# A change to a kernel

A Trainium2 kernel in Tile for eight cores. Each change is traced through the code before it is run; then its result is given, and at the end why.

## The inputs

From the reference program:

~~~python
D_MODEL = 1024
BATCH = 1
SEQ = 512
DEPTH = 1
CHUNK = 64
Q_BLOCK = 128
PLE_DIM = 256
D_MIX = D_MODEL
D_ATTN = D_MIX // 2
D_CONV = D_MIX - D_ATTN
N_HEADS_A = 4
HEAD_DIM_V = D_ATTN // N_HEADS_A
HEAD_DIM_QK = HEAD_DIM_V // 2
CONV_WIDTH = 3
N_IN_PARTS = 8
D_IN = 4 * D_ATTN + 4 * D_CONV
EPS = 1e-6
SUBLN_EPS = 1e-5
DEPTH_2 = 2
N_A_LAYERS = DEPTH_2 // 2
N_B_LAYERS = DEPTH_2 - N_A_LAYERS
CHUNK_2 = 128
A_WIDTH = 2 * D_MODEL
A_GROUPS = 8
A_GROUP_CH = A_WIDTH // A_GROUPS
HEAD_DIM = 64
N_Q_HEADS = D_MODEL // HEAD_DIM
N_KV_HEADS = 4
Q_PER_KV = N_Q_HEADS // N_KV_HEADS
B_WIDTH = N_Q_HEADS * HEAD_DIM
KV_WIDTH = N_KV_HEADS * HEAD_DIM
WINDOW = 128
BLOCK = 128
_drawn_inputs = setup_float32
def setup_float32(seed=0):
    out = dict(first_inputs(seed))
    for name, value in second_inputs(seed + 1).items():
        if name != "x":
            out[name + "_2"] = value
    return out
def setup_float32(seed=0):
    import zlib
    import numpy as np
    out = dict(_drawn_inputs(seed))
    spreads = {}
    factors = {'lambda_k1': 2.773,
     'lambda_q2': 2.922,
     'subln_gain': 13.305,
     'post_norm_gain': 8.912,
     'ple_norm_gain': 17.183,
     'a_ln_g_2': 17.826,
     'a_ln_b_2': 42.163,
     'a_b_s_2': 4.994,
     'a_pre_g_2': 2.682,
     'a_post_g_2': 4.545,
     'kv_norm_g_2': 3.906,
     'b_sinks_2': 30.096,
     'b_pre_g_2': 4.098,
     'b_post_g_2': 17.644}
    for name, (base, spread) in spreads.items():
        noise = np.random.default_rng([zlib.crc32(name.encode()), seed]).standard_normal(out[name].shape)
        drawn = base * np.exp(spread * noise) if base else spread * noise
        out[name] = __import__('jax').numpy.asarray(drawn.astype(out[name].dtype))
    for name, factor in factors.items():
        out[name] = (out[name] * factor).astype(out[name].dtype)
    return out
def setup_inputs():
    return {k: jnp.asarray(v).astype(jnp.bfloat16) for k, v in setup_float32(0).items()}
~~~

## The kernel

This version passes the check below. Parts that the changes do not touch are left out, as marked.

~~~python
# ... lines 1 to 6 stand in the diff
F32 = mybir.dt.float32
AF = mybir.ActivationFunctionType
OP = mybir.AluOpType
AX = mybir.AxisListType
NEG = -1.0e30
ALL = ("core_a", "core_b", "hbm")
def input_shard_spec():
    return {
        "conv_w": (None, None, ALL),
        "a_w_s_2": (None, ALL, None, None),
        "a_b_s_2": (None, ALL, None),
# ... lines 18 to 24 stand in the diff
             gv="h8", vall="h8", kall="b8", vn="v2", pw="v2", hxb="c8", x1b="c8", h2="c8", kl="sg", vl="zs", h3r="f8b",
             gu0="f0", gu1="f1", th0="f2", th1="f4", su0="f5", su1="f7b", zt0="f3", zt1="f7")
def _tables():
    bf = ml_dtypes.bfloat16
    t = np.arange(128)[:, None]
    s = np.arange(128)[None, :]
# ... lines 31 to 38 left out
    hi = np.zeros((128, 8, 192), np.float32)
# ... lines 40 to 54 left out
def kernel(tc, ins, outs):
    nc = tc.nc
    V, S, G, T, SY = nc.vector, nc.scalar, nc.gpsimd, nc.tensor, nc.sync
    out = outs[0]
    RG = [list(range(8))]
    pid = nc.partition_id()
# ... lines 61 to 67 left out
    ET = mybir.EngineType
    def bc_in(ap, n):
        return ap.unsqueeze(2).to_broadcast([ap.shape[0], ap.shape[1], n])
    def bc_mid(ap, n):
        return ap.unsqueeze(1).to_broadcast([ap.shape[0], n, ap.shape[1]])
    pair = np.tile(np.eye(64, dtype=np.float32), (2, 2))
    pair_d = nc.inline_tensor(pair, name="tab_pair")
    with tc.manual_schedule(engines={ET.PE, ET.Activation, ET.DVE, ET.Pool, ET.SP}), tc.sbuf_pool(name="w", bufs=1) as wp, tc.sbuf_pool(name="a", bufs=1) as ap_, \
            tc.sbuf_pool(name="r", bufs=2) as rp, tc.psum_pool(name="ps", bufs=8) as pp:
        def ps(dt=F32, name="bank"):
            return pp.tile([128, 512 if dt == F32 else 1024], dt, name=name, tag="b")
        def at(shape, dt, name, tag=None):
            return ap_.tile(shape, dt, name=name, tag=tag or SHARE.get(name, name))
        xt = at([128, 4, 1024], BF, "xt")
        xd = ins["x"][0].rearrange("(t p) d -> p t d", p=128)
        ident = at([128, 128], BF, "ident")
# ... lines 84 to 88 left out
        S.dma_start(out=ident[:], in_=eye_d[:, :])
        S.dma_start(out=gr1[0:8, :], in_=ins["pre_norm_gain"][0].rearrange("(k p) -> k p", p=128))
        S.dma_start(out=gr1[8:11, 64:128], in_=ins["conv_w"][0])
# ... lines 92 to 94 left out
        def wdma(out, in_, after=None, lim=3):
            d = SY.dma_start(out=out, in_=in_)
            for t in ([after] if after is not None else []) + ([sent[-lim]] if len(sent) >= lim else []):
                tc.add_manual_dep(d.ins, t.ins.name, SYNC, reason="weight pacing")
            sent.append(d)
        def wload(name, shape, src, n=1, tag=None, dst=None, after=None, lim=3, lo=0, hi=None):
            w = dst if dst is not None else wp.tile(shape, BF, name=name, tag=tag or name)
            step = shape[1] // n
            for i in range(lo, n if hi is None else hi):
                wdma(w[:, i * step:(i + 1) * step, :], src[:, i * step:(i + 1) * step, :], after=after if i == lo else None, lim=lim)
            return w
# ... lines 106 to 110 left out
        qa = at([66, 512], HF, "qa")
        ka = at([66, 512], HF, "ka")
# ... lines 113 to 119 left out
        SY.dma_start(out=wA[:, :, 384:512],
                     in_=wid[:, bass.ds((pid // 2) * 128 + 1024, 128)].rearrange("(k p) c -> p k c", p=128))
        SY.dma_start(out=corr[:], in_=corr_d[bass.ds(pid, 1), :, :].rearrange("o p s -> (o p) s"))
        SY.dma_start(out=ka[64:66, :], in_=alibi_d[bass.ds(pid, 1), :, :].rearrange("o p s -> (o p) s"))
        for col, base in ((4, 2048), (5, 3584)):
            wa_col(col, base)
        SY.dma_start(out=xo[:], in_=ins["x"][0][bass.ds(pid * 64, 64), :])
        SY.dma_start(out=po[:], in_=ins["p"][0, 0][bass.ds(pid * 64, 64), :])
        w1 = wp.tile([128, 8, 1024], BF, name="w1", tag="w1")
        w_oa = w1[:, 0:4, :]
        w_ple = w1[:, 4:6, :]
        wload("w_za", [128, 8, 512], wid[:, 1536:2048].rearrange("(k p) c -> p k c", p=128), 2, dst=w_za)
        wload("w_ple", [128, 2, 1024], ins["w_ple_proj"][0].rearrange("(k p) c -> p k c", p=128), dst=w_ple)
        wod = ins["w_out"][0]
        w_oc = wp.tile([128, 8, 1024], BF, name="w_oc", tag="w2")
        for i in range(2):
# ... lines 136 to 147 stand in the diff
        lamr = at([128, 4, 64], BF, "lamr")
        for i, nm in enumerate(["lambda_q1", "lambda_q2", "lambda_k1", "lambda_k2"]):
            G.dma_start(out=lamr[:, i, :], in_=ins[nm][0:1, :].to_broadcast([128, 64]))
        for i, nm in enumerate(["post_norm_gain", "ple_norm_gain", "a_pre_g_2", "a_post_g_2", None, "b_pre_g_2"]):
            src = ins["kv_norm_g_2"][:] if nm is None else ins[nm][0]
            G.dma_start(out=gr[8 * i:8 * (i + 1), :], in_=src.rearrange("(k p) -> k p", p=128))
        G.dma_start(out=gr[64:65, :], in_=ins["subln_gain"][0:1, :])
        G.dma_start(out=gr[65:67, :], in_=ins["a_ln_g_2"][0].rearrange("(k p) -> k p", p=128))
        G.dma_start(out=gr[67:69, :], in_=ins["a_ln_b_2"][0].rearrange("(k p) -> k p", p=128))
        idh = at([128, 128], HF, "idh")
        ones = at([128, 128], BF, "ones")
        V.memset(ones[:], 1.0)
        zer = at([128, 512], BF, "zer")
        V.memset(zer[:], 0.0)
        eps6 = at([128, 1], F32, "eps6")
# ... lines 163 to 174 stand in the diff
                T.matmul(b[:, 0:w], zer[:, 0:128], zer[:, 0:w], start=True, stop=True, skip_group_check=True)
        warm(9)
        gp = ps(BF)
        T.transpose(gp[:, 0:128], gr1[:], ident[:])
        gains1 = at([128, 11], F32, "gains1")
        V.tensor_copy(gains1[:], gp[:, 0:11])
        g_pre = gains1[:, 0:8]
        cw = gains1[:, 8:11]
# ... lines 183 to 234 stand in the diff
            for k in range(8):
                T.matmul(b[:, 0:512], wA[:, k, col * 128:(col + 1) * 128], hT[:, k, :], start=(k == 0), stop=(k == 7))
            return b
        def mmT(w, rhs_list, ncol=8, off=0, bank=None):
            b = bank if bank is not None else ps()
            for c in range(ncol):
                for i, (k, r) in enumerate(rhs_list):
                    T.matmul(b[:, c * 64:(c + 1) * 64], w[:, k, off + c * 128:off + (c + 1) * 128], r, start=(i == 0), stop=(i == len(rhs_list) - 1))
            return b
        def k3(b, n=8):
# ... lines 245 to 265 stand in the diff
            cv = at([128, 512], F32, "cv")
            G.tensor_scalar(cv[64:128, :], gsb[64:128, 0:512], cw[64:128, 0:1], None, OP.mult)
            cv1 = at([128, 512], F32, "cvb")
            G.tensor_scalar(cv1[64:128, :], gsb[64:128, 1:513], cw[64:128, 1:2], None, OP.mult)
            G.tensor_tensor(cv[64:128, :], cv[64:128, :], cv1[64:128, :], OP.add)
            IO = [3, 2, 1, 0]
# ... lines 272 to 275 left out
            for i in IO:
                n = (i + 1) * 128
                sbk[i] = ps()
                T.matmul(sbk[i][:, 0:n], qa[:, i * 128:n], ka[:, 0:n], start=True, stop=False)
                T.matmul(sbk[i][:, i * 128:n], ident[:], corr[:], start=False, stop=True)
            b3 = proj(2)
            zb = mmT(w_za, [(k, hxb[:, k, :]) for k in range(8)], ncol=4)
            for i in IO:
                n = (i + 1) * 128
                V.tensor_reduce(ngm[:, i:i + 1], sbk[i][:, 0:n], AX.X, OP.max, negate=True)
            for i in IO:
                n = (i + 1) * 128
# ... lines 288 to 296 stand in the diff
                V.tensor_scalar(pr[i][:], pr[i][:], den[:, i:i + 1], None, OP.mult)
                if i == 1:
                    V.scalar_tensor_tensor(cv[64:128, :], gsb[64:128, 2:514], cw[64:128, 2:3], cv[64:128, :], OP.mult, OP.add)
            cvb = at([128, 512], F32, "cvb")
            G.tensor_tensor(cvb[64:128, :], cv[64:128, :], bh[64:128, :], OP.mult)
            oT = ps()
            warm(4, oT)
            pt = {}
            for i in IO:
                tbs[i] = ps(HF)
                for j in range(i + 1):
                    T.transpose(tbs[i][:, j * 128:(j + 1) * 128], pr[i][:, j * 128:(j + 1) * 128], idh[:])
            zt = at([128, 512], F32, "zt")
            m1c = at([128, 8, 64], BF, "m1c")
            for i in IO:
                n = (i + 1) * 128
                pt[i] = at([128, n], HF, "pt%d" % i)
                if i in (2,):
                    S.copy(pt[i][:], tbs[i][:, 0:n])
                else:
# ... lines 317 to 323 stand in the diff
            n1 = cc.remote_dma_broadcast_einops(rcc[64:128], m1c[64:128], remote_sem=cc.sems[0], rearrange="R p S f -> S p R f")
            n2 = cc.remote_dma_broadcast_einops(rca[:], m1a[:], remote_sem=cc.sems[1], rearrange="R p S f -> S p R f")
            g1 = cc.last_trigger
            cc.wait_inc(cc.sems[0], n1, acquire=[rcc[64:128]])
            cc.wait_inc(cc.sems[1], n2, acquire=[rca[:]])
        gp = ps(BF)
        T.transpose(gp[:, 0:128], gr[:], ident[:])
        tp = ps(BF)
        for k in range(2):
            T.transpose(tp[:, 512 + k * 64:512 + (k + 1) * 64], po[:, k * 128:(k + 1) * 128], ident[0:64, 0:64])
        for k in range(8):
            T.transpose(tp[:, k * 64:(k + 1) * 64], xo[:, k * 128:(k + 1) * 128], ident[0:64, 0:64])
        gains = at([128, 72], F32, "gains")
        V.tensor_copy(gains[:], gp[:, 0:72])
        g_post, g_ple, g_apre, g_apost, g_kv, g_bpre = [gains[:, 8 * i:8 * i + 8] for i in range(6)]
        pT = at([128, 2, 64], BF, "pT")
        V.tensor_copy(fl(pT[:]), tp[:, 512:640])
        eb = mmT(w_ple, [(k, pT[:, k, :]) for k in range(2)])
# ... lines 342 to 358 left out
        x0 = at([128, 8, 64], F32, "x0")
        def rstd2(banks, scale, name):
            b = ps()
            for i, src in enumerate(banks):
                sq = rp.tile([128, 4, 64], BF, name="sq", tag="sq")
# ... lines 364 to 368 left out
            S.activation(r[:], r[:], AF.Exp, scale=-0.5)
            return r
        def open2():
            bs = [ps(), ps()]
            for b in bs:
                T.matmul(b[:, 0:256], zer[:, 0:128], zer[:, 0:256], start=True, stop=False, skip_group_check=True)
            return bs
        def acc2(bs, w, ks, last, kb=0, p0=0, p1=128):
            for h in range(2):
                for c in range(4):
                    for i, (k, r) in enumerate(ks):
# ... lines 380 to 387 stand in the diff
        rv = rca[:].rearrange("p (h m) f -> p h m f", m=2)
        dd = at([128, 4, 64], F32, "dd")
        i_dd = V.scalar_tensor_tensor(dd[:], rv[:, :, 1, :], neglam[:], rv[:, :, 0, :], OP.mult, OP.add)
        dsq = at([128, 4, 64], BF, "dsq")
        S.activation(dsq[:], dd[:], AF.Square)
        sb = ps()
        T.matmul(sb[:, 0:256], ones[:], fl(dsq[:]), start=True, stop=True)
        V.scalar_tensor_tensor(dd[:], dd[:], g_sub[:], zs[:], OP.mult, OP.mult)
        rd = at([128, 4, 64], F32, "rd")
        S.activation(fl(rd[:]), sb[:, 0:256], AF.Ln, bias=eps5[:], scale=1.0 / 128)
        S.activation(rd[:], rd[:], AF.Exp, scale=-0.5)
        at_b = at([128, 4, 64], HF, "at_b")
        V.tensor_tensor(at_b[:], dd[:], rd[:], OP.mult)
        e_sb = at([128, 8, 64], F32, "e_sb")
# ... lines 402 to 420 stand in the diff
        def norm_res(banks, g, res, rname, tname, oname):
            t = at([128, 8, 64], F32, tname)
            o = at([128, 8, 64], F32, oname)
            r = rstd2([v3(b) for b in banks], 1.0 / 1024, rname)
# ... lines 425 to 457 stand in the diff
        h2 = at([128, 8, 64], BF, "h2")
        h2a = at([128, 8, 8, 64], BF, "h2a")
        for h in range(2):
            V.tensor_tensor(h2[:, H[h], :], t2[:, H[h], :], bc_mid(r2[:], 4), OP.mult)
        S.preload_act_table_set("gelu_apprx_tanh_and_others")
        with tc.collective(replica_groups=RG, shared_outs=[h2a[:]], sems=2) as cc:
            ns = [cc.remote_dma_broadcast_einops(h2a[:, :, H[h], :], h2[:, H[h], :], remote_sem=cc.sems[h], repeat="R p k f -> S p R k f") for h in range(2)]
# ... lines 465 to 470 stand in the diff
        tp = ps(BF)
        T.transpose(tp[:, 0:128], wm[:], ident[:])
        V.tensor_copy(wst[:], tp[:, 0:128])
        rb = ps()
        T.matmul(rb[:, 0:128], ones[:], wst[:], start=True, stop=True)
        hbs = at([128, 128], F32, "hbs")
        V.tensor_scalar(hbs[:], bs_bc[:], 0.5, None, OP.mult)
# ... lines 478 to 484 stand in the diff
        vbk = [ps() for _ in range(4)]
        for h in range(2):
            for n in range(4):
                for k in range(4 * h, 4 * h + 4):
                    for j in range(2):
                        T.matmul(vbk[n][64 * j:64 * j + 64, 0:256], h2a[:, 2 * n + j, k, :], w_a[:, k, 0:256], start=(k == 0), stop=(k == 7))
        with tc.collective(replica_groups=RG, shared_outs=[sta[:]], sems=1) as cc:
            for n in range(4):
                S.activation(gv[:, n, :], vbk[n][:, 0:256], AF.Gelu_apprx_tanh, accum_out=st[:, 0, n:n + 1])
                junk = rp.tile([128, 1024], BF, name="junk", tag="junk")
                V.scalar_tensor_tensor(junk[:, 0:256], gv[:, n, :], 1.0, gv[:, n, :], OP.mult, OP.mult, accum_out=st[:, 1, n:n + 1])
# ... lines 496 to 505 stand in the diff
            wdma(w_b[:, :, i * 256:(i + 1) * 256], wbd[:, :, i * 256:(i + 1) * 256], after=after)
        for i in range(2):
            wb_in(i)
        def uzmm(off, h0=0, h1=8):
            b = ps()
            for k in range(8):
                T.matmul(b[:, 0:(h1 - h0) * 64].rearrange("p (r f) -> p r f", f=64), w_a[:, k, off:off + 128], h2a[:, h0:h1, k, :], start=(k == 0), stop=(k == 7))
            return b
        ya = at([128, 2, 8, 64], BF, "ya")
        yb = at([128, 2, 512], BF, "yb")
        with tc.collective(replica_groups=RG, shared_outs=[ya[:]], sems=2) as cc:
# ... lines 517 to 531 left out
            zt0 = at([128, 512], F32, "zt0")
# ... lines 533 to 541 left out
            zt1 = at([128, 512], F32, "zt1")
            HC = [slice(0, 256), slice(256, 512)]
# ... lines 544 to 546 left out
            G.tensor_tensor(zt1[:, HC[0]], zt1[:, HC[0]], gu1[:, HC[0]], OP.mult)
            s1 = []
            sbs = []
            for c in range(2):
                sb = ps()
                sbs.append(sb)
                for n in range(4):
                    T.matmul(sb[:, n * 128:(n + 1) * 128], vn[:, n, c * 128:(c + 1) * 128], wst[:], start=True, stop=True)
            z1b = uzmm(640, 4, 8)
            for c in range(2):
                s1.append(at([128, 512], F32, "su%d" % c))
# ... lines 558 to 569 stand in the diff
            g4 = cc.last_trigger
# ... lines 571 to 577 stand in the diff
            for wi, w in enumerate((w_ao0, w_ao1)):
                ks = [(k % 8, ya[:, c, k // 2, :]) for k in range(8 * wi, 8 * wi + 8) if k % 2 == c]
                i_ao = acc2(aob, w, ks, c == 1 and wi == 1)
        wb_in(2, after=g4)
        for i in range(3, 8):
# ... lines 583 to 586 left out
        SY.dma_start(out=bias_hi[:], in_=hi_d[:, :, :])
        SY.dma_start(out=bias_lo[:], in_=lo_d[:, :, :])
        SY.dma_start(out=startm[:], in_=start_d[bass.ds(pid, 1), :].to_broadcast([128, 192]))
# ... lines 590 to 598 left out
        SY.dma_start(out=pairm[:], in_=pair_d[:, :])
        kall = at([128, 10, 256], BF, "kall")
        vall = at([64, 10, 256], BF, "vall")
        G.memset(kall[:, 0:2, :], 0.0)
        G.memset(vall[:, 0:2, :], 0.0)
        t3, h3, r3 = norm_res(aob, g_apost, x2, "r3", "t3", "h3")
        hkb = at([128, 8, 64], BF, "hkb")
        hbb = at([128, 8, 64], BF, "hbb")
        for h in range(2):
            V.tensor_tensor(t3[:, H[h], :], t3[:, H[h], :], bc_mid(r3[:], 4), OP.mult)
            V.tensor_tensor(h3[:, H[h], :], t3[:, H[h], :], x2[:, H[h], :], OP.add)
            V.tensor_tensor(hkb[:, H[h], :], h3[:, H[h], :], bc_in(g_kv[:, H[h]], 64), OP.mult)
            G.tensor_tensor(hbb[:, H[h], :], h3[:, H[h], :], bc_in(g_bpre[:, H[h]], 64), OP.mult)
        sq4 = at([128, 8, 64], BF, "sq4")
# ... lines 613 to 619 stand in the diff
                    T.matmul(kb[64 * j:64 * j + 64, g * 64:(g + 1) * 64], w_kv[:, k, g * 64:(g + 1) * 64], hkb[:, k, :], start=(k == 0), stop=(k == 7))
        rb4 = ps()
        for k in range(8):
            T.matmul(rb4[:, 0:64], ones[:], sq4[:, k, :], start=(k == 0), stop=(k == 7))
        for k in range(8):
            T.matmul(rb4[0:64, 64:65], sq4[:, k, :], ones[:, 0:1], start=(k == 0), stop=(k == 7))
        vb2 = ps()
        for k in range(8):
            T.matmul(vb2[0:64, 0:256], hkb[:, k, :], w_kv[:, k, 256:512], start=(k == 0), stop=(k == 7))
        r4 = at([128, 65], F32, "r4")
        S.activation(r4[:, 0:64], rb4[:, 0:64], AF.Ln, bias=eps6[:], scale=1.0 / 1024)
# ... lines 631 to 636 left out
        with tc.collective(replica_groups=RG, shared_outs=[kall[:, 2:10, :], vall[:, 2:10, :]], sems=2) as cc:
            V.tensor_tensor(ksd[:].rearrange("p (g r) -> p g r", g=4), kb[:, 0:256].rearrange("p (g r) -> p g r", g=4), bc_mid(r4[:, 0:64], 4), OP.mult)
            S.activation(vsd[:], vb2[0:64, 0:256], AF.Copy, scale=r4[0:64, 64:65])
            n1 = cc.remote_dma_broadcast_einops(kall[:, 2:10, :], ksd[:], remote_sem=cc.sems[0], repeat="R p f -> S p R f")
            n2 = cc.remote_dma_broadcast_einops(vall[:, 2:10, :], vsd[:], remote_sem=cc.sems[1], repeat="R p f -> S p R f")
            g5 = cc.last_trigger
            cc.wait_inc(cc.sems[0], n1, acquire=[kall[:, 2:10, :]])
            cc.wait_inc(cc.sems[1], n2, acquire=[vall[:, 2:10, :]])
# ... lines 645 to 649 left out
        for tau in range(8):
            V.tensor_tensor(bhi[:, tau, :], bias_hi[:, tau, :], startm[:], OP.add)
        sinkf = at([128, 8], F32, "sinkf")
        V.tensor_copy(sinkf[:], sinkb[:])
        qT = at([128, 8, 64], BF, "qT")
        V.tensor_tensor(qT[:], k3(qb), bc_mid(r4q[:], 8), OP.mult)
        banks = {}
        for gp_ in range(2):
            for j in range(2):
                b = ps()
                banks[j, gp_] = b
                for gi in range(2):
                    g = 2 * gp_ + gi
# ... lines 663 to 682 stand in the diff
        pw = at([128, 8, 192], BF, "pw")
        ptw = at([64, 8, 3, 128], BF, "ptw")
        def pv(t, gp_, j):
            return t[:].rearrange("p (g j) -> p g j", j=2)[:, 2 * gp_:2 * gp_ + 2, j:j + 1].rearrange("p g j -> p (g j)")
        order = [(0, 0), (0, 1), (1, 0), (1, 1)]
        nsink = at([128, 8], F32, "nsink")
        V.tensor_scalar(nsink[:], sinkf[:], -1.0, None, OP.mult)
        for gp_, j in order:
            b = banks[j, gp_]
            lo = 64 * j
            for gi in range(2):
# ... lines 694 to 755 stand in the diff
        V.scalar_tensor_tensor(fl(y2[:]), ob[:], 0.5, fl(zsl[:]), OP.mult, OP.mult)
        fb = ps()
        warm(4, fb)
        for k in range(8):
            for j in range(2):
                T.matmul(fb[64 * j:64 * j + 64, :], y2[:, k, :], w_bo[:, k, 512 * j:512 * j + 512], start=(k == 0), stop=(k == 7))
        junk = rp.tile([128, 1024], BF, name="junk", tag="junk")
        ss5 = at([128, 1], F32, "ss5")
        S.activation(junk[:, 0:512], fb[:], AF.Square, accum_out=ss5[:])
        tf = at([128, 512], F32, "tf")
        V.tensor_tensor(tf[:], fb[:], gbrow[:], OP.mult)
        pb = ps()
        T.matmul(pb[:, 0:1], pairm[:], ss5[:], start=True, stop=True)
        r5 = at([128, 1], F32, "r5")
        S.activation(r5[:], pb[:, 0:1], AF.Ln, bias=eps6[:], scale=1.0 / 1024)
# ... lines 771 to 780 stand in the diff
~~~

## The check

Each version is built for the chip and then run in the instruction-level simulator with its race detector on. The run must end, and the outputs must be finite and agree with the reference within bounds. A version can fail by a data race, a semaphore race, a deadlock, NaN or inf, wrong values, a read of memory that it has not written, or a refusal by the build. The simulator fills memory that was never written with NaN and refuses most reads of bytes that still belong to an earlier tile. Tile gives a tile its slot at its first write; tiles of one tag take their slots in the order in which the code first writes them, while other ready work may be reordered; a deadlock over slots is found when the kernel is built.

## Change 1, to the kernel above

~~~diff
--- before.py
+++ after.py
@@ -1,6 +1,9 @@
+import math
 import numpy as np
 import ml_dtypes
 import concourse.bass as bass
+from concourse.libnrt import PhysicalAddress, logical_to_physical_core_id
+from concourse.replica_groups import get_dma_mask_from_physical
 from concourse import mybir
 BF = mybir.dt.bfloat16
 HF = mybir.dt.float16
@@ -18,7 +21,7 @@
         "a_ln_g_2": (None, ALL),
         "a_ln_b_2": (None, ALL),
     }
-SHARE = dict(csb="f0", cv="f1", bh="f2", thc="f3", zt="f4", cvb="f5", e_sb="f6", x0="f7", x1="f0", thg="f1",
+SHARE = dict(csb="f0", cv="f1", bh="f2", thc="f3", zt="f6", zr1="f7", cvb="f8", e_sb="f6", x0="f7", x1="f0", thg="f1",
              x2="f8", t1="f2", t2="f3", tg="f4", h3="f3", t3="f2", zr="f0", thz="f1", zsl="f4", tf="f5",
              xt="b8", h2a="b8", hT="h8", ptw="h8", gsb="c1", ya="c1", m1a="c2", y2="c2", m1c="c3", h3h="c3",
              vsb="c4", hkb="c4", rca="c5", hbb="c5", rcc="c6", qT="c6", xo="c7", orow="c7", yb="c7",
@@ -136,12 +139,12 @@
             SY.dma_start(out=w_oc[64:128, 4 * i:4 * i + 4, :],
                          in_=wod[512 + 256 * i:768 + 256 * i, :].rearrange("(r p) c -> p r c", p=64))
         wload("w_oa", [128, 4, 1024], wod[0:512, :].rearrange("(k p) c -> p k c", p=128), 2, dst=w_oa)
-        w_g = wload("w_g", [128, 8, 1024], ins["w_ple_gate"][0].rearrange("(k p) c -> p k c", p=128), 4)
+        wg_src = ins["w_ple_gate"][0].rearrange("(k p) c -> p k c", p=128)
+        w_g = wload("w_g", [128, 8, 1024], wg_src, 4, hi=2, lim=2)
         waid = ins["a_w_in_2"][0]
         w_a = wp.tile([128, 8, 768], BF, name="w_a")
         def wa_in(j, base, after=None):
             wdma(w_a[:, :, j * 256:(j + 1) * 256], waid[:, bass.ds(pid * 256 + base, 256)].rearrange("(k p) c -> p k c", p=128), after=after)
-        wa_in(0, 2048)
         ws = at([128, 128], BF, "ws")
         bs_bc = at([128, 128], BF, "bs_bc")
         G.memset(gr[:], 0.0)
@@ -163,12 +166,16 @@
         V.memset(eps6[:], 1e-6)
         eps5 = at([128, 1], F32, "eps5")
         V.memset(eps5[:], 1e-5)
+        ln8 = at([128, 1], F32, "ln8")
+        V.memset(ln8[:], math.log(8.0))
         nhalf = at([128, 4], F32, "nhalf")
         V.memset(nhalf[:], -0.5)
         gsb = at([128, 514], BF, "gsb")
         V.memset(gsb[64:128, 0:2], 0.0)
         V.memset(qa[64:66, :], 1.0)
         V.tensor_copy(idh[:], ident[:])
+        identf = at([128, 128], F32, "identf")
+        V.tensor_copy(identf[:], ident[:])
         def warm(n, bank=None, w=512):
             b = bank if bank is not None else ps()
             for _ in range(n):
@@ -183,52 +190,26 @@
         hT = at([128, 8, 512], HF, "hT")
         ssx = at([128, 4], F32, "ssx")
         rsx = at([128, 4], F32, "rsx")
-        xn = [at([128, 1024], HF, "xn%d" % t, "f%d" % (3 + t)) for t in range(4)]
+        onesf = at([128, 128], F32, "onesf")
+        V.memset(onesf[:], 1.0)
+        dg = at([128, 4, 128], F32, "dg", "f3")
         def sq_x(t):
             junk = rp.tile([128, 1024], BF, name="junk", tag="junk")
-            if t == 2:
-                V.scalar_tensor_tensor(junk[:], xt[:, t, :], 1.0, xt[:, t, :], OP.mult, OP.mult, accum_out=ssx[:, t:t + 1])
-            else:
-                S.activation(junk[:], xt[:, t, :], AF.Square, accum_out=ssx[:, t:t + 1])
+            S.activation(junk[:], xt[:, t, :], AF.Square, accum_out=ssx[:, t:t + 1])
         def rs_x(t):
             S.activation(rsx[:, t:t + 1], ssx[:, t:t + 1], AF.Ln, bias=eps6[:], scale=1.0 / 1024)
             S.activation(rsx[:, t:t + 1], rsx[:, t:t + 1], AF.Exp, scale=-0.5)
-        def xn_x(t):
-            V.tensor_scalar(xn[t][:], xt[:, t, :], rsx[:, t:t + 1], None, OP.mult)
         def tr_x(t):
-            tp = ps(HF)
+            tp = ps(BF)
             for k in range(8):
-                T.transpose(tp[:, k * 128:(k + 1) * 128], xn[t][:, k * 128:(k + 1) * 128], idh[:])
-            return tp
-        def ev_x(t, tp):
-            if t == 3:
-                for k in range(8):
-                    S.activation(hT[:, k, t * 128:(t + 1) * 128], tp[:, k * 128:(k + 1) * 128], AF.Copy, scale=g_pre[:, k:k + 1])
-            else:
-                V.tensor_tensor(hT[:, :, t * 128:(t + 1) * 128], tp[:].rearrange("p (k r) -> p k r", k=8), bc_in(g_pre, 128), OP.mult)
-        sq_x(0)
-        rs_x(0)
-        sq_x(1)
-        rs_x(1)
-        xn_x(0)
-        tp0 = tr_x(0)
-        warm(1)
-        xn_x(1)
-        tp1 = tr_x(1)
-        warm(4)
-        sq_x(2)
-        ev_x(0, tp0)
-        sq_x(3)
-        rs_x(2)
-        rs_x(3)
-        xn_x(2)
-        tp2 = tr_x(2)
-        xn_x(3)
-        tp3 = tr_x(3)
-        warm(2)
-        ev_x(1, tp1)
-        ev_x(2, tp2)
-        ev_x(3, tp3)
+                T.transpose(tp[:, k * 128:(k + 1) * 128], xt[:, t, k * 128:(k + 1) * 128], ident[:])
+            V.tensor_tensor(hT[:, :, t * 128:(t + 1) * 128], tp[:].rearrange("p (k r) -> p k r", k=8), bc_in(g_pre, 128), OP.mult)
+        for t in range(4):
+            tr_x(t)
+            warm((3, 2, 2, 3)[t])
+            sq_x(t)
+            rs_x(t)
+            G.tensor_scalar(dg[:, t, :], identf[:], rsx[:, t:t + 1], None, OP.mult)
         S.preload_act_table_set("exp_and_others")
         def proj(col):
             b = ps()
@@ -245,21 +226,29 @@
             return b[:, 0:n * 64].rearrange("p (k r) -> p k r", k=n)
         def fl(t):
             return t.rearrange("p k r -> p (k r)")
+        b1 = proj(0)
+        rbp = ps()
+        for t in range(4):
+            T.matmul(rbp[:, t * 128:(t + 1) * 128], onesf[:], dg[:, t, :], start=True, stop=True)
+        rb_ = at([128, 512], F32, "rb_", "f4")
+        S.copy(rb_[:], rbp[:])
+        r2b = at([128, 512], F32, "r2b", "f5")
+        S.activation(r2b[64:128, :], rbp[64:128, :], AF.Square)
+        V.scalar_tensor_tensor(qa[0:64, :], b1[0:64, :], 0.125, rb_[0:64, :], OP.mult, OP.mult)
+        csb = at([128, 512], F32, "csb")
+        V.tensor_tensor(csb[64:128, :], b1[64:128, :], r2b[64:128, :], OP.mult)
+        b2 = proj(1)
+        V.tensor_tensor(ka[0:64, :], b2[0:64, :], rb_[0:64, :], OP.mult)
+        V.tensor_tensor(gsb[64:128, 2:514], b2[64:128, :], csb[64:128, :], OP.mult)
         hxb = at([128, 8, 64], HF, "hxb")
-        V.tensor_copy(hxb[:], hT[:, :, bass.ds(pid * 64, 64)])
-        b1 = proj(0)
-        S.activation(qa[0:64, :], b1[0:64, :], AF.Copy, scale=0.125)
-        csb = at([128, 512], F32, "csb")
-        S.copy(csb[64:128, :], b1[64:128, :])
-        b2 = proj(1)
-        V.tensor_copy(ka[0:64, :], b2[0:64, :])
-        V.tensor_tensor(gsb[64:128, 2:514], b2[64:128, :], csb[64:128, :], OP.mult)
+        V.tensor_tensor(hxb[:], hT[:, :, bass.ds(pid * 64, 64)], rb_[:, bass.ds(pid * 64, 64)].unsqueeze(1).to_broadcast([128, 8, 64]), OP.mult)
         vb = ps()
         for t in range(4):
             for k in range(8):
                 T.matmul(vb[:, t * 128:(t + 1) * 128], hT[:, k, t * 128:(t + 1) * 128], wA[:, k, 384:512], start=(k == 0), stop=(k == 7))
         vsb = at([128, 4, 128], HF, "vsb")
-        S.copy(vsb[:].rearrange("p t d -> p (t d)"), vb[:])
+        for t in range(4):
+            S.activation(vsb[:, t, :], vb[:, t * 128:(t + 1) * 128], AF.Copy, scale=rsx[:, t:t + 1])
         rca = at([128, 8, 64], HF, "rca")
         rcc = at([128, 8, 64], BF, "rcc")
         with tc.collective(replica_groups=RG, shared_outs=[rca[:], rcc[64:128]], sems=2) as cc:
@@ -288,9 +277,12 @@
                 pr[i] = at([128, n], HF, "pr%d" % i)
                 S.activation(pr[i][:], sbk[i][:, 0:n], AF.Exp, bias=ngm[:, i:i + 1], accum_out=den[:, i:i + 1])
             thc = at([128, 512], F32, "thc")
-            S.activation(thc[64:128, :], b3[64:128, :], AF.Tanh, scale=0.5)
+            zr1 = at([128, 512], F32, "zr1")
+            V.tensor_tensor(zr1[64:128, :], b3[64:128, :], rb_[64:128, :], OP.mult)
+            S.activation(thc[64:128, :], zr1[64:128, :], AF.Tanh, scale=0.5)
             bh = at([128, 512], F32, "bh")
             S.activation(bh[64:128, :], b3[0:64, :], AF.Copy, scale=0.5)
+            G.tensor_tensor(bh[64:128, :], bh[64:128, :], rb_[64:128, :], OP.mult)
             tbs = {}
             for i in IO:
                 V.reciprocal(den[:, i:i + 1], den[:, i:i + 1])
@@ -317,7 +309,7 @@
                     V.tensor_copy(pt[i][:], tbs[i][:, 0:n])
                 for j in range(i + 1):
                     T.matmul(oT[:, i * 128:n], vsb[:, j, :], pt[i][:, j * 128:(j + 1) * 128], start=(j == 0), stop=(j == i))
-            V.scalar_tensor_tensor(zt[64:128, :], thc[64:128, :], 1.0, b3[64:128, :], OP.add, OP.mult)
+            V.scalar_tensor_tensor(zt[64:128, :], thc[64:128, :], 1.0, zr1[64:128, :], OP.add, OP.mult)
             V.tensor_tensor(m1c[64:128].rearrange("p s f -> p (s f)"), cvb[64:128, :], zt[64:128, :], OP.mult)
             m1a = at([128, 8, 64], HF, "m1a")
             S.copy(m1a[:].rearrange("p s f -> p (s f)"), oT[:])
@@ -380,8 +372,11 @@
                         m = T.matmul(bs[h][:, c * 64:(c + 1) * 64], w[p0:p1, k, (4 * h + c) * 128:(4 * h + c + 1) * 128], r,
                                      start=False, stop=(last and i == len(ks) - 1), skip_group_check=True)
             return m
+        S.copy(fl(x0[:]), tp[:, 0:512])
+        x0h = at([128, 8, 64], HF, "x0h", "c8")
+        V.tensor_copy(fl(x0h[:]), tp[:, 0:512])
         mixb = [ps(), ps()]
-        warm(5, mixb[0])
+        warm(3, mixb[0])
         for b in mixb:
             T.matmul(b[:, 0:256], zer[:, 0:128], zer[:, 0:256], start=True, stop=False, skip_group_check=True)
         acc2(mixb, w_oc, [(r, rcc[64:128, r, :]) for r in range(8)], False, p0=64)
@@ -402,19 +397,20 @@
         V.scalar_tensor_tensor(e_sb[:], k3(eb), 0.5, bc_in(g_ple, 64), OP.mult, OP.mult)
         sqe = at([128, 8, 64], BF, "sq4")
         S.activation(sqe[:], k3(eb), AF.Square)
-        S.copy(fl(x0[:]), tp[:, 0:512])
-        warm(4, sb)
+        g0 = mmT(w_g, [(k, x0h[:, k, :]) for k in range(8)])
         acc2(mixb, w_oa, [(k, at_b[:, k, :]) for k in range(4)], True)
         re_b = ps()
         for k in range(8):
             T.matmul(re_b[:, 0:64], ones[:], sqe[:, k, :], start=(k == 0), stop=(k == 7))
-        wa_in(1, 0, after=g1)
+        wload("w_g", [128, 8, 1024], wg_src, 4, dst=w_g, lo=2, after=g1)
+        wa_in(0, 2048)
+        wa_in(1, 0)
         wa_in(2, 4096)
         SY.dma_start(out=ws[:], in_=ins["a_w_s_2"][0, 0])
         SY.dma_start(out=bs_bc[:], in_=ins["a_b_s_2"][0].to_broadcast([128, 128]))
         wao_d = ins["a_w_out_2"][0].rearrange("(k p) c -> p k c", p=128)
         w_ao0 = wload("w_ao0", [128, 8, 1024], wao_d[:, 0:8, :], 4, tag="w0")
-        w_ao1 = wload("w_ao1", [128, 8, 1024], wao_d[:, 8:16, :], 4, tag="w1", hi=2)
+        w_ao1 = wload("w_ao1", [128, 8, 1024], wao_d[:, 8:16, :], 4, tag="w1", hi=0)
         H = [slice(0, 4), slice(4, 8)]
         def v3(b):
             return b[:, 0:256].rearrange("p (k r) -> p k r", k=4)
@@ -425,33 +421,47 @@
             for h in range(2):
                 V.tensor_tensor(t[:, H[h], :], v3(banks[h]), bc_in(g[:, H[h]], 64), OP.mult)
             return t, o, r
-        t1, x1, r1 = norm_res(mixb, g_post, x0, "r1", "t1", "x1")
+        t1 = at([128, 8, 64], HF, "t1", "c3")
+        x1 = at([128, 8, 64], F32, "x1")
+        g_post8 = at([128, 8], F32, "g_post8")
+        V.tensor_scalar(g_post8[:], g_post, 0.125, None, OP.mult)
+        gb = [ps(), ps()]
+        for b in gb:
+            T.matmul(b[:, 0:256], zer[:, 0:128], zer[:, 0:256], start=True, stop=False, skip_group_check=True)
+        sq1 = [rp.tile([128, 4, 64], BF, name="sq", tag="sq") for _ in range(2)]
+        for h in range(2):
+            V.tensor_tensor(t1[:, H[h], :], v3(mixb[h]), bc_in(g_post8[:, H[h]], 64), OP.mult)
+            S.activation(sq1[h][:], v3(mixb[h]), AF.Square)
+        acc2(gb, w_g, [(k, t1[:, k, :]) for k in range(4)], False)
+        rb1 = ps()
+        for h in range(2):
+            for k in range(4):
+                T.matmul(rb1[:, 0:64], ones[:], sq1[h][:, k, :], start=(h == 0 and k == 0), stop=(h == 1 and k == 3))
+        acc2(gb, w_g, [(k, t1[:, k, :]) for k in range(4, 8)], True)
+        r1 = at([128, 64], F32, "r1")
+        S.activation(r1[:], rb1[:, 0:64], AF.Ln, bias=eps6[:], scale=1.0 / 1024)
+        S.activation(r1[:], r1[:], AF.Exp, scale=-0.5, bias=ln8[:])
         r_e = at([128, 64], F32, "r_e")
         S.activation(r_e[:], re_b[:, 0:64], AF.Ln, bias=eps6[:], scale=1.0 / 1024)
         S.activation(r_e[:], r_e[:], AF.Exp, scale=-0.5)
+        S.preload_act_table_set("exp_and_others")
+        V.tensor_tensor(x1[:], t1[:], bc_mid(r1[:], 8), OP.mult)
+        V.tensor_tensor(x1[:], x1[:], x0[:], OP.add)
         G.tensor_tensor(e_sb[:], e_sb[:], bc_mid(r_e[:], 8), OP.mult)
-        S.preload_act_table_set("exp_and_others")
-        x1b = at([128, 8, 64], HF, "x1b")
-        gb = [ps(), ps()]
-        warm(5, gb[0])
-        for b in gb:
-            T.matmul(b[:, 0:256], zer[:, 0:128], zer[:, 0:256], start=True, stop=False, skip_group_check=True)
-        for h in range(2):
-            V.tensor_tensor(t1[:, H[h], :], t1[:, H[h], :], bc_mid(r1[:], 4), OP.mult)
-            V.tensor_tensor(x1b[:, H[h], :], t1[:, H[h], :], x0[:, H[h], :], OP.add)
-            acc2(gb, w_g, [(k, x1b[:, k, :]) for k in range(4 * h, 4 * h + 4)], h == 1)
-        G.tensor_tensor(x1[:], t1[:], x0[:], OP.add)
+        lg = at([128, 8, 64], F32, "lg", "f2")
         thg = at([128, 8, 64], F32, "thg")
         x2 = at([128, 8, 64], F32, "x2")
         tg = at([128, 8, 64], F32, "tg")
+        warm(3)
         for h in range(2):
-            S.activation(thg[:, H[h], :], v3(gb[h]), AF.Tanh, scale=0.5)
+            V.tensor_tensor(lg[:, H[h], :], v3(gb[h]), bc_mid(r1[:], 4), OP.mult)
+            V.tensor_tensor(lg[:, H[h], :], lg[:, H[h], :], k3(g0)[:, H[h], :], OP.add)
+            S.activation(thg[:, H[h], :], lg[:, H[h], :], AF.Tanh, scale=0.5)
         S.preload_act_table_set("natural_log_exp_and_others")
         t2 = at([128, 8, 64], F32, "t2")
         for h in range(2):
             V.scalar_tensor_tensor(tg[:, H[h], :], thg[:, H[h], :], 1.0, e_sb[:, H[h], :], OP.add, OP.mult)
             V.tensor_tensor(x2[:, H[h], :], tg[:, H[h], :], x1[:, H[h], :], OP.add)
-        warm(3)
         r2 = rstd2([x2[:, H[0], :], x2[:, H[1], :]], 1.0 / 1024, "r2")
         for h in range(2):
             V.tensor_tensor(t2[:, H[h], :], x2[:, H[h], :], bc_in(g_apre[:, H[h]], 64), OP.mult)
@@ -465,6 +475,7 @@
             g2 = cc.last_trigger
             for h in range(2):
                 cc.wait_inc(cc.sems[h], ns[h], acquire=[h2a[:, :, H[h], :]])
+        wload("w_ao1", [128, 8, 1024], wao_d[:, 8:16, :], 4, dst=w_ao1, after=g2)
         wst = at([128, 128], BF, "wst")
         wm = at([128, 128], BF, "wm")
         G.affine_select(out=wm[:], in_=ws[:], compare_op=OP.is_ge, fill=0.0, base=0, pattern=[[-1, 128]], channel_multiplier=1)
@@ -478,7 +489,7 @@
         add = at([128, 2, 128], F32, "add")
         for c in range(2):
             V.scalar_tensor_tensor(add[:, c, :], rb[:, 0:128], hln[:, 2 + c:3 + c], hbs[:], OP.mult, OP.add)
-        warm(14)
+        warm(9)
         gv = at([128, 4, 256], F32, "gv")
         st = at([128, 2, 4], F32, "st")
         sta = at([128, 8, 8], F32, "sta")
@@ -496,10 +507,9 @@
             n1 = cc.remote_dma_broadcast_einops(sta[:], st[:].rearrange("p a n -> p (a n)"), remote_sem=cc.sems[0], repeat="R p f -> S p R f")
             g3 = cc.last_trigger
             cc.wait_inc(cc.sems[0], n1, acquire=[sta[:]])
-        wload("w_ao1", [128, 8, 1024], wao_d[:, 8:16, :], 4, dst=w_ao1, lo=2, after=g3)
         w_kv = wp.tile([128, 8, 512], BF, name="w_kv")
         for c, nm in enumerate(("w_k_2", "w_v_2")):
-            wdma(w_kv[:, :, 256 * c:256 * c + 256], ins[nm].rearrange("(k p) c -> p k c", p=128))
+            wdma(w_kv[:, :, 256 * c:256 * c + 256], ins[nm].rearrange("(k p) c -> p k c", p=128), after=g3 if c == 0 else None)
         w_b = wp.tile([128, 8, 2048], BF, name="w_b")
         wbd = ins["b_w_in_2"][0].rearrange("(k p) c -> p k c", p=128)
         def wb_in(i, after=None):
@@ -558,12 +568,12 @@
                 V.scalar_tensor_tensor(s1[c][:].rearrange("p (n t) -> p n t", n=4), sbs[c][:].rearrange("p (n t) -> p n t", n=4), hln[:, c:c + 1],
                                        bc_mid(add[:, c, :], 4), OP.mult, OP.add)
                 if c == 0:
-                    V.tensor_tensor(yb[:, 0, :], s1[0][:], zt0[:], OP.mult)
+                    G.tensor_tensor(yb[:, 0, :], s1[0][:], zt0[:], OP.mult)
             n0 = cc.remote_dma_broadcast_einops(ya[:, 0], yb[:, 0, :].rearrange("p (s f) -> p s f", f=64), remote_sem=cc.sems[0], rearrange="R p S f -> S p R f")
-            V.tensor_tensor(yb[:, 1, HC[0]], s1[1][:, HC[0]], zt1[:, HC[0]], OP.mult)
             S.activation(th1[:, HC[1]], z1b[:, 0:256], AF.Tanh, scale=0.5)
             S.preload_act_table_set("natural_log_exp_and_others")
             V.scalar_tensor_tensor(zt1[:, HC[1]], th1[:, HC[1]], 1.0, z1b[:, 0:256], OP.add, OP.mult)
+            V.tensor_tensor(yb[:, 1, HC[0]], s1[1][:, HC[0]], zt1[:, HC[0]], OP.mult)
             V.tensor_tensor(zt1[:, HC[1]], zt1[:, HC[1]], gu1[:, HC[1]], OP.mult)
             V.tensor_tensor(yb[:, 1, HC[1]], s1[1][:, HC[1]], zt1[:, HC[1]], OP.mult)
             n1 = cc.remote_dma_broadcast_einops(ya[:, 1], yb[:, 1, :].rearrange("p (s f) -> p s f", f=64), remote_sem=cc.sems[1], rearrange="R p S f -> S p R f")
@@ -571,7 +581,7 @@
             cc.wait_inc(cc.sems[0], n0, acquire=[ya[:, 0]])
             cc.wait_inc(cc.sems[1], n1, acquire=[ya[:, 1]])
         aob = [ps(), ps()]
-        warm(5, aob[0])
+        warm(10, aob[0])
         for b in aob:
             T.matmul(b[:, 0:256], zer[:, 0:128], zer[:, 0:256], start=True, stop=False, skip_group_check=True)
         for c in range(2):
@@ -613,7 +623,7 @@
         for h in range(2):
             S.activation(sq4[:, H[h], :], h3[:, H[h], :], AF.Square)
         kb = ps()
-        warm(6, kb)
+        warm(8, kb)
         for g in range(4):
             for k in range(8):
                 for j in range(2):
@@ -663,20 +673,12 @@
                     o = b[:, gi * 192:(gi + 1) * 192]
                     T.matmul(o, ident[:], bhi[:, 2 * g + j, :], start=(gi == 0), stop=False, skip_group_check=True)
                     T.matmul(o, ident[:], bias_lo[:, 2 * g + j, :], start=False, stop=False, skip_group_check=True)
-        zbk = mmT(w_b, [(k, hbb[:, k, :]) for k in range(8)], off=1024)
-        zr = at([128, 8, 64], F32, "zr")
-        V.tensor_tensor(zr[:], k3(zbk), bc_mid(r4[:, 0:64], 8), OP.mult)
-        thz = at([128, 8, 64], F32, "thz")
-        S.activation(thz[:], zr[:], AF.Tanh, scale=0.5)
         h3h = at([128, 8, 64], HF, "h3h")
         S.copy(h3h[:], h3[:])
         kl = at([128, 3, 256], BF, "kl")
         vl = at([64, 3, 256], BF, "vl")
         V.tensor_copy(kl[:], kall[:, bass.ds(pid, 3), :])
         i_vl = V.tensor_copy(vl[:], vall[:, bass.ds(pid, 3), :])
-        zsl = at([128, 8, 64], F32, "zsl")
-        G.tensor_tensor(zsl[:], thz[:], zr[:], OP.mult)
-        G.tensor_tensor(zsl[:], zsl[:], zr[:], OP.add)
         mx = at([128, 8], F32, "mx")
         es = at([128, 8], F32, "es")
         den2 = at([128, 8], F32, "den2")
@@ -694,62 +696,73 @@
                 g = 2 * gp_ + gi
                 T.matmul(b[:, gi * 192:(gi + 1) * 192].rearrange("p (s f) -> p s f", s=3), fl(qT[lo:lo + 64, 2 * g:2 * g + 2, :]),
                          kl[lo:lo + 64, :, g * 64:(g + 1) * 64], start=False, stop=True, skip_group_check=True)
-        def s_max(gp_, j):
-            b = banks[j, gp_]
-            V.tensor_reduce(pv(mx, gp_, j), b[:, 0:384].rearrange("p (g s) -> p g s", g=2), AX.X, OP.max, negate=True)
-            V.tensor_tensor(pv(mx, gp_, j), pv(mx, gp_, j), pv(nsink, gp_, j), OP.min)
-            V.tensor_tensor(pv(es, gp_, j), pv(sinkf, gp_, j), pv(mx, gp_, j), OP.add)
-            for gi in range(2):
-                tau = 2 * (2 * gp_ + gi) + j
-                S.activation(pw[:, tau, :], b[:, gi * 192:(gi + 1) * 192], AF.Exp, bias=mx[:, tau:tau + 1], accum_out=den2[:, tau:tau + 1])
-            S.activation(pv(es, gp_, j), pv(es, gp_, j), AF.Exp)
         ob = ps()
         tb3 = ps(HF)
         for k in range(8):
             T.transpose(tb3[64 * (k // 4):64 * (k // 4) + 64, (k % 4) * 128:(k % 4 + 1) * 128], h3h[:, k, :], idh[:])
-        warm(8, ob)
+        zbk = mmT(w_b, [(k, hbb[:, k, :]) for k in range(8)], off=1024)
+        warm(6, ob)
+        def s_max(gp_):
+            sl = slice(4 * gp_, 4 * gp_ + 4)
+            for j in range(2):
+                V.tensor_reduce(pv(mx, gp_, j), banks[j, gp_][:, 0:384].rearrange("p (g s) -> p g s", g=2), AX.X, OP.max, negate=True)
+            V.tensor_tensor(mx[:, sl], mx[:, sl], nsink[:, sl], OP.min)
+            V.tensor_tensor(es[:, sl], sinkf[:, sl], mx[:, sl], OP.add)
+        def s_exp(gp_):
+            sl = slice(4 * gp_, 4 * gp_ + 4)
+            for tau in range(4 * gp_, 4 * gp_ + 4):
+                S.activation(pw[:, tau, :], banks[tau % 2, gp_][:, (tau // 2 % 2) * 192:(tau // 2 % 2 + 1) * 192], AF.Exp, bias=mx[:, tau:tau + 1], accum_out=den2[:, tau:tau + 1])
+                if tau == 4 * gp_:
+                    S.activation(es[:, sl], es[:, sl], AF.Exp)
         tbk = {}
-        def s_norm(gp_, j):
-            V.tensor_tensor(pv(den2, gp_, j), pv(den2, gp_, j), pv(es, gp_, j), OP.add)
-            V.reciprocal(pv(den2, gp_, j), pv(den2, gp_, j))
+        def s_norm(pair_):
+            sl = slice(2 * pair_, 2 * pair_ + 2)
+            V.tensor_tensor(den2[:, sl], den2[:, sl], es[:, sl], OP.add)
+            V.reciprocal(den2[:, sl], den2[:, sl])
             tb = ps(BF)
-            for gi in range(2):
-                tau = 2 * (2 * gp_ + gi) + j
-                V.tensor_scalar(pw[:, tau, :], pw[:, tau, :], den2[:, tau:tau + 1], None, OP.mult)
+            for i in range(2):
+                tau = 2 * pair_ + i
+                (V if i == 0 else G).tensor_scalar(pw[:, tau, :], pw[:, tau, :], den2[:, tau:tau + 1], None, OP.mult)
                 for s_ in range(3):
-                    T.transpose(tb[0:64, (gi * 3 + s_) * 128:(gi * 3 + s_ + 1) * 128], pw[:, tau, s_ * 64:(s_ + 1) * 64], ident[:])
-            tbk[gp_, j] = tb
+                    T.transpose(tb[0:64, (i * 3 + s_) * 128:(i * 3 + s_ + 1) * 128], pw[:, tau, s_ * 64:(s_ + 1) * 64], ident[:])
+            tbk[pair_] = tb
             warm(2, ob)
-        def s_copy(n):
-            gp_, j = order[n]
-            tb = tbk[gp_, j]
-            for gi in range(2):
-                tau = 2 * (2 * gp_ + gi) + j
-                src = tb[0:64, gi * 384:(gi + 1) * 384]
-                dst = ptw[:, tau].rearrange("p s q -> p (s q)")
-                if n == 3 and gi == 1:
-                    S.copy(dst, src)
-                else:
-                    V.tensor_copy(dst, src)
-        s_max(*order[0])
-        s_max(*order[1])
-        s_norm(*order[0])
-        s_max(*order[2])
-        s_norm(*order[1])
-        s_copy(0)
-        s_max(*order[3])
+        def s_copy(pair_, act):
+            src = tbk[pair_][0:64, 0:768]
+            dst = ptw[:, 2 * pair_:2 * pair_ + 2].rearrange("p a s q -> p (a s q)")
+            if act == 2:
+                V.tensor_copy(dst[:, 0:384], src[:, 0:384])
+                S.copy(dst[:, 384:768], src[:, 384:768])
+            elif act:
+                S.copy(dst, src)
+            else:
+                V.tensor_copy(dst, src)
+        s_max(0)
+        s_exp(0)
+        s_max(1)
+        s_exp(1)
+        zr = at([128, 8, 64], F32, "zr")
+        V.tensor_tensor(zr[:], k3(zbk), bc_mid(r4[:, 0:64], 8), OP.mult)
+        thz = at([128, 8, 64], F32, "thz")
+        S.activation(thz[:], zr[:], AF.Tanh, scale=0.5)
         S.preload_act_table_set("natural_log_exp_and_others")
-        s_norm(*order[2])
-        s_copy(1)
-        s_norm(*order[3])
-        s_copy(2)
-        s_copy(3)
-        for n, (gp_, j) in enumerate(order):
-            for gi in range(2):
-                g = 2 * gp_ + gi
-                tau = 2 * g + j
-                for s_ in range(3):
-                    T.matmul(ob[64 * j:64 * j + 64, g * 128:(g + 1) * 128], vl[:, s_, g * 64:(g + 1) * 64], ptw[:, tau, s_, :], start=(s_ == 0), stop=(s_ == 2))
+        s_norm(0)
+        s_norm(1)
+        s_copy(0, 0)
+        s_norm(2)
+        s_copy(1, 0)
+        s_norm(3)
+        zsl = at([128, 8, 64], F32, "zsl")
+        G.tensor_tensor(zsl[:], thz[:], zr[:], OP.mult)
+        G.tensor_tensor(zsl[:], zsl[:], zr[:], OP.add)
+        s_copy(2, 1)
+        s_copy(3, 2)
+        for tau in range(8):
+            g, j = tau // 2, tau % 2
+            for s_ in range(3):
+                T.matmul(ob[64 * j:64 * j + 64, g * 128:(g + 1) * 128], vl[:, s_, g * 64:(g + 1) * 64], ptw[:, tau, s_, :], start=(s_ == 0), stop=(s_ == 2))
+        oall = wp.tile([128, 7, 512], BF, name="oall", tag="w0")
+        G.memset(oall[:], 0.0)
         h3r = at([128, 512], F32, "h3r")
         S.copy(h3r[:], tb3[:, 0:512])
         y2 = at([128, 8, 64], BF, "y2")
@@ -771,10 +784,20 @@
         S.activation(r5[:], r5[:], AF.Exp, scale=-0.5)
         orow = at([128, 512], BF, "orow")
         V.scalar_tensor_tensor(orow[:], tf[:], r5[:], h3r[:], OP.mult, OP.add)
-        oall = wp.tile([128, 8, 512], BF, name="oall", tag="w0")
         with tc.collective(replica_groups=RG, shared_outs=[oall[:]], sems=1) as cc:
-            n1 = cc.remote_dma_broadcast_einops(oall[:], orow[:], remote_sem=cc.sems[0], repeat="R p f -> S p R f")
-            cc.wait_inc(cc.sems[0], n1, acquire=[oall[:]])
+            for arm in tc.SwitchCoreId([ET.Pool], n=512):
+                rank = arm.logical % 8
+                dst = logical_to_physical_core_id(arm.logical - rank, arm.node_id_4)
+                if rank == 0:
+                    cc.wait_entry_barrier(synchronizes=[oall[:]])
+                    total = sum(bin(get_dma_mask_from_physical(logical_to_physical_core_id(arm.logical + r, arm.node_id_4), dst)).count("1") for r in range(1, 8))
+                    cc.wait_inc(cc.sems[0], total, acquire=[oall[:]])
+                else:
+                    to = PhysicalAddress.from_phys(dst, node_id=arm.node_id_4)
+                    cc.remote_dma(oall[:, rank - 1, :], orow[:], remote_sem=cc.sems[0], pid=to.pnc, routing_id=to.rid,
+                                  dma_engine_mask=get_dma_mask_from_physical(arm.pa.phys, dst))
         ov = out[0].rearrange("(r p) d -> p r d", p=64)
-        SY.dma_start(out=ov[:, :, 0:512], in_=oall[0:64])
-        S.dma_start(out=ov[:, :, 512:1024], in_=oall[64:128])
+        for j, q in enumerate((SY, S)):
+            q.dma_start(out=ov[:, 0, 512 * j:512 * j + 512], in_=orow[64 * j:64 * j + 64, :])
+        for j, q in enumerate((SY, S)):
+            q.dma_start(out=ov[:, 1:8, 512 * j:512 * j + 512], in_=oall[64 * j:64 * j + 64])
~~~

### Trace

1. Inventory, in the diff's order.
- Imports: `math`, `PhysicalAddress`, `logical_to_physical_core_id`, mask helper.
- SHARE: `zt` to f6, `zr1` in f7, `cvb` to f8.
- Weights: `w_g` loaded with `n=4, hi=2, lim=2`; `wa_in(0, 2048)` moved later.
- Constants: `ln8`, `identf`, `onesf`.
- Input norm: `xn` (f3 to f6) removed; `dg` in f3; `hT` holds x times gain without the row scale.
- Projections: `rbp` bank, `rb_` in f4, `r2b` in f5; `vsb` scaled per token block.
- Conv gate: `zr1`, `bh` times `rb_`.
- Gate: `x0` copied earlier, `x0h` in c8, bank `g0`; rest of `w_g` loaded `lo=2, after=g1`; `t1` in c3, `lg` in f2, `rb1` bank.
- `w_ao1` with `hi=0`, then a full load after `g2`; `w_kv` paced on `g3`; `yb` moved partly to GpSimd; warm counts.
- Window attention: softmax by group, `zbk`, `zr`, `zsl` moved.
- Output: `oall` `[128, 7, 512]`, memset, seven senders to rank 0.

2. Input scaling. `dg[:, t, :]` is `identf` times `rsx[:, t]`, so `onesf.T @ dg` puts token r's scale in column r of every partition. Four 128-column matmuls make 512 fp32 columns, one 2 KiB bank. `qa` takes one factor, `ka` one. `gsb` is `b2 * csb` with `csb = b1 * r2b`, and `r2b` is the square, so both factors of the product are covered. `vsb` has tokens on partitions, and `scale=rsx[:, t:t + 1]` is per partition. `hxb` gets the matching 64 columns of `rb_`. The algebra holds.

3. Do the moved tags overlap? `rb_` (f4) is last read by `zr1`, `bh` and `hxb`; the next printed f4 writer is `tg`, and `zt` has left for f6. `r2b` (f5) is read by `csb`; `cvb` has left for f8, where `cv1` under the same name is consumed by the `cv` add before `cvb` is written. `dg` (f3) precedes `thc`. `zr1` (f7) is read by the `zt` line before `S.copy(fl(x0[:]), ...)`. `t1` in c3 (1024 B) follows `m1c` and precedes `h3h`. `lg` in f2 follows `bh` and precedes `th0`. The writers come in one order per tag.

4. New GpSimd operands: `dg` from `identf` and `rsx`; `bh` with `rb_`; `yb` from `s1[0]` and `zt0`; `pw` with `den2`; `oall` in its memset. All are SBUF, so the rule that GpSimd cannot access PSUM is kept. `r2b` and `rb_` are read from `rbp` by ScalarE, which may read PSUM.

5. Conv gate: `zt = (tanh(zr1/2) + 1) * zr1` and `bh = 0.5 * b3[0:64] * rb_`. This matches the old values once `b3` is scaled.

6. Weight loads of `w_g`. The first call is `w_g = wload("w_g", [128, 8, 1024], wg_src, 4, hi=2, lim=2)`. In `wload`, `step = shape[1] // n` is 8 // 4 = 2 and the loop is `range(lo, hi)` = 0, 1. i = 0 writes k 0:2; i = 1 writes k 2:4. Planes 4 to 7 remain unwritten here. The second call is `wload("w_g", ..., dst=w_g, lo=2, after=g1)`: i = 2 writes 4:6 and i = 3 writes 6:8.

7. Who reads planes 4 to 7 first? The suspect is `g0 = mmT(w_g, [(k, x0h[:, k, :]) for k in range(8)])`. In `mmT`, c = 0 runs k = 0, 1, 2, 3 on written planes, then k = 4 reads `w_g[:, 4, 0:128]`; a middle trip c = 4, k = 5 reads `w_g[:, 5, 512:640]`; the last, c = 7, k = 7, reads `w_g[:, 7, 896:1024]`.

8. Is the second load emitted before that? The printed order is: `S.activation(sqe[:], ...)`, then `g0 = mmT(...)`, then `acc2(mixb, w_oa, ...)`, then the `re_b` loop, and only then the `lo=2` load. `wdma` calls `SY.dma_start` immediately, so the trace records the reads first. Tile derives dependencies from access history, so the later DMA becomes a write after a read and waits for the `g0` matmuls; nothing makes those matmuls wait for it.

9. Could other bytes stand there? `w_g` has its own tag `"w_g"` in a pool with `bufs=1`, and no other printed tile uses it. Unprinted lines 342 to 358 sit between, but are unchanged, and the old version loaded all of `w_g` in the one `wload` now cut to `hi=2`; no printed line fills planes 4 to 7 earlier. So the matmul at c = 0, k = 4 reads memory never written. Left to run, NaN would reach `lg`, `thg`, and onward.

10. Later gate readers: `acc2(gb, w_g, ... range(4, 8))` comes after the `lo=2` load and is covered. `r1` carries factor 8 by `bias=ln8`, cancelling `g_post8`; `lg = gb*r1 + g0` is the right split of W(t1 r1 + x0). Banks around here: `eb`, `tp`, two `mixb`, `sb`, `g0`, `re_b` are seven; `tp`, `eb` and `sb` are read out before `gb` and `rb1` need theirs.

11. `w_ao1` with `hi=0` issues no DMA; the load after `g2` fills all eight planes before the `aob` matmuls, which come after it in the code. That one is ordered properly, in contrast with `w_g`.

12. Window softmax: each `tb` holds 2 × 3 × 128 = 768 bf16 of 1024. The four `banks` are consumed by `s_exp` before the `s_norm` banks are needed; `ob`, `tb3`, `zbk` add three. Every `ptw` plane 0 to 7 is copied before the last matmuls.

13. Output: rank r writes slot r − 1, so slots 0 to 6; rank 0 writes its own `orow` and `oall[:, 0:7]` to rows 1:8. Other ranks read the memset zeros. No unwritten byte appears there.

14. Weighing: the `w_g` read in `g0` is certain on every schedule and sits well before the attention and output changes. The forecast is a read of never-written memory, with NaN as its consequence rather than the first failure.

Verdict before the run: it reads memory that it has not written, or goes out of bounds (chance of passing: 4 in 100).

### Result

The version read memory that it had not written, or went out of bounds.

~~~text
concourse.bass_interp.WorkerFailure: Worker process crashed during simulation: 1 (exit code 1), 2 (exit code 1), 3 (exit code 1), 4 (exit code 1), 5 (exit code 1), 6 (exit code 1), 7 (exit code 1), 8 (exit code 1)
Worker 1 raised RuntimeError: Attempt to read data for sbuf tensor w_g_154 (id: 18) accessed memory that's uninitialized
(The other workers' errors are in this exception's `raised`, and on stderr.)
~~~

## Trying a fix

Steps 6 to 9 of the trace found this: `w_g_154` in the message is the `w_g` tile, and the read is the one in `g0 = mmT(...)` at k = 4 to 7. The repair records the `lo=2` load before `g0`, so those matmuls wait for it.

~~~diff
--- before.py
+++ after.py
@@ -398,4 +398,5 @@
         sqe = at([128, 8, 64], BF, "sq4")
         S.activation(sqe[:], k3(eb), AF.Square)
+        wload("w_g", [128, 8, 1024], wg_src, 4, dst=w_g, lo=2, after=g1)
         g0 = mmT(w_g, [(k, x0h[:, k, :]) for k in range(8)])
         acc2(mixb, w_oa, [(k, at_b[:, k, :]) for k in range(4)], True)
@@ -403,5 +404,4 @@
         for k in range(8):
             T.matmul(re_b[:, 0:64], ones[:], sqe[:, k, :], start=(k == 0), stop=(k == 7))
-        wload("w_g", [128, 8, 1024], wg_src, 4, dst=w_g, lo=2, after=g1)
         wa_in(0, 2048)
         wa_in(1, 0)
~~~

The load of planes 4:8 now precedes every reader of them, so `g0` reads only written bytes. No printed SyncE transfer lies between the two places, so the order of the transfers, the pacing after `g1` and the order of the banks stay as they were. The load depends on nothing that follows `g0`, so no cycle forms. What remains is a fault that the early stop hid, most likely in the final send to rank 0. Chance of passing: 83 in 100.

The patched version passed the check.

The run confirms that planes 4 to 7 were the fault and shows no second one behind them; it was not run on a chip. The patch is a cure: the load is recorded before the reads in `g0`. The matmuls of `acc2(mixb, w_oa, ...)` still stand behind `g0`, which now waits for a load paced after `g1`. By the code's order, moving `g0` below the load's old place would also put the writes before the reads; that form was not run.

## Why change 1 failed

The deciding rule is that a read must follow a write of its bytes. It comes from the check, and since Tile takes dependencies in the order in which the code issues accesses, a producer has to be issued before its reader. The old kernel was protected because its single `wload` filled all eight planes before any reader.

A chip would be harmed too (not run): by the code's order, `g0` multiplies whatever bytes planes 4 to 7 hold, and `lg` takes the result.

The trace in hindsight. The forecast was right. Step 7 with step 8 decided it, and both hold, as do the plane counts in step 6.

Steps 3, 9 and 10 lean partly on left-out lines: tag writers, another filler of `w_g`, and bank users there may stand in them. The message settles the doubt in step 9: no earlier line had filled the bytes read. The patched version passed the same check with this load alone moved, so what steps 2, 5, 10, 11, 12 and 13 conclude about the rest of the change agrees with the run, though no run tested those parts one by one.

To carry over. When a change splits one weight load into an early part and a late part, list which planes each part fills and check that every new early reader of the tile, here `g0`, comes after the part that fills the planes it reads.
